# A change to a kernel

A Trainium2 kernel in Tile. Each change is traced through the code before it is run; then its result is given, and at the end why.

## The inputs

From the reference program:

~~~python
D_MODEL = 1024
BATCH = 1
SEQ = 512
DEPTH = 1
D_RNN = D_MODEL // 2
N_RNN_BLOCKS = 8
RNN_BLOCK = D_RNN // N_RNN_BLOCKS
CONV_WIDTH = 4
CONV_LEFT = 2
LRU_C = 8.0
N_ATTN_HEADS = 8
HEAD_DIM = 64
D_ATTN = N_ATTN_HEADS * HEAD_DIM
DILATED_PATTERNS = ((128, 1), (512, 4), (2048, 16))
Q_BLOCK = 128
N_BUCKETS = 32
MAX_DISTANCE = 1024
D_MIX = D_RNN + D_ATTN
D_IN = 2 * D_RNN + 3 * D_ATTN
D_FF = 4 * D_MODEL
EPS = 1e-6
NEG_INF = -1e30
kernel_name = "hybrid_rglru_dilated_attn_block"
_drawn_inputs = setup_inputs
def setup_inputs(seed: int = 0) -> dict:
    key = jax.random.key(seed)
    ks = jax.random.split(key, 24)
    f32 = jnp.float32
    def nrm(k, shape, s):
        return jax.random.normal(k, shape, f32) * s
    def gain(k, shape):
        return 1.0 + 0.02 * jax.random.normal(k, shape, f32)
    def lam(k):
        u = jax.random.uniform(k, (DEPTH, D_RNN), f32, minval=0.9, maxval=0.999)
        s = u ** (1.0 / LRU_C)
        return jnp.log(s) - jnp.log1p(-s)
    return {
        "x": jax.random.normal(ks[0], (BATCH, SEQ, D_MODEL), f32),
        "attn_norm_g": gain(ks[1], (DEPTH, D_MODEL)),
        "w_in": nrm(ks[2], (DEPTH, D_MODEL, D_IN), D_MODEL ** -0.5),
        "conv_w": nrm(ks[3], (DEPTH, CONV_WIDTH, D_RNN), CONV_WIDTH ** -0.5),
        "conv_b": nrm(ks[4], (DEPTH, D_RNN), 0.01),
        "lru_wa_fwd": nrm(ks[5], (DEPTH, N_RNN_BLOCKS, RNN_BLOCK, RNN_BLOCK), RNN_BLOCK ** -0.5),
        "lru_ba_fwd": nrm(ks[6], (DEPTH, D_RNN), 0.01),
        "lru_wx_fwd": nrm(ks[7], (DEPTH, N_RNN_BLOCKS, RNN_BLOCK, RNN_BLOCK), RNN_BLOCK ** -0.5),
        "lru_bx_fwd": nrm(ks[8], (DEPTH, D_RNN), 0.01),
        "lru_lam_fwd": lam(ks[9]),
        "lru_wa_bwd": nrm(ks[10], (DEPTH, N_RNN_BLOCKS, RNN_BLOCK, RNN_BLOCK), RNN_BLOCK ** -0.5),
        "lru_ba_bwd": nrm(ks[11], (DEPTH, D_RNN), 0.01),
        "lru_wx_bwd": nrm(ks[12], (DEPTH, N_RNN_BLOCKS, RNN_BLOCK, RNN_BLOCK), RNN_BLOCK ** -0.5),
        "lru_bx_bwd": nrm(ks[13], (DEPTH, D_RNN), 0.01),
        "lru_lam_bwd": lam(ks[14]),
        "rel_bias": nrm(ks[15], (N_BUCKETS, N_ATTN_HEADS), 0.5),
        "norm_rnn_g": gain(ks[16], (DEPTH, D_RNN)),
        "norm_attn_g": gain(ks[17], (DEPTH, D_ATTN)),
        "w_out": nrm(ks[18], (DEPTH, D_MIX, D_MODEL), D_MIX ** -0.5),
        "mlp_norm_g": gain(ks[19], (DEPTH, D_MODEL)),
        "w_up": nrm(ks[20], (DEPTH, D_MODEL, D_FF), D_MODEL ** -0.5),
        "w_down": nrm(ks[21], (DEPTH, D_FF, D_MODEL), D_FF ** -0.5),
        "final_norm_g": gain(ks[22], (D_MODEL,)),
    }
def setup_inputs(seed=0):
    import zlib
    import numpy as np
    out = dict(_drawn_inputs(seed))
    spreads = {}
    factors = {'lru_ba_fwd': 41.056,
     'lru_bx_fwd': 31.713,
     'lru_ba_bwd': 41.651,
     'lru_bx_bwd': 30.773,
     'norm_rnn_g': 74.933,
     'norm_attn_g': 79.315,
     'mlp_norm_g': 14.172,
     'final_norm_g': 22.615}
    for name, (base, spread) in spreads.items():
        noise = np.random.default_rng([zlib.crc32(name.encode()), seed]).standard_normal(out[name].shape)
        drawn = base * np.exp(spread * noise) if base else spread * noise
        out[name] = __import__('jax').numpy.asarray(drawn.astype(out[name].dtype))
    for name, factor in factors.items():
        out[name] = (out[name] * factor).astype(out[name].dtype)
    return out
~~~

## The kernel

This version passes the check below. Parts that the changes do not touch are left out, as marked.

~~~python
import math
from collections import deque
from contextlib import ExitStack
import numpy as np
import concourse.bass as bass
import concourse.tile as tile
from concourse import mybir
from concourse._compat import with_exitstack
from concourse.masks import make_identity
FT = mybir.dt.float32
FR = mybir.dt.float32r
AF = mybir.ActivationFunctionType
OP = mybir.AluOpType
P = 128
S = 512
D = 1024
KD = D // P
NH = 8
DH = 64
# ... lines 20 to 31 left out
TH = S // 2
NL = 3
WN = 160
NBC = NH * 2 * S // P
NK = TH + WN
# ... lines 37 to 39 left out
for _n, _w in (("w0", 4), ("w1", 4), ("w2", 4), ("w3", 4), ("cb", 4),
# ... lines 41 to 48 left out
QUADS = ((4, 8, 12), (0, 8, 12, 4))
ON_ACT = {(h, f, k) for h in range(2) for f in QUADS[h] if (h, f) != (0, 4) for k in ("21", "22", "t3", "t4")}
OSEQ = ("11", "s2", "s3", "s4", "21", "s1", "22")
# ... lines 52 to 77 left out
@with_exitstack
def hybrid_kernel(ctx: ExitStack, tc, xw0, xw, xn, w_in, w_v, w_out, w_up, w_dn, gates, vecs, bias, fg, out):
    nc = tc.nc
    consts = ctx.enter_context(tc.tile_pool(name="consts", bufs=1))
    big = ctx.enter_context(tc.tile_pool(name="big", bufs=1))
    stream = ctx.enter_context(tc.tile_pool(name="stream", bufs=3))
    work = ctx.enter_context(tc.tile_pool(name="work", bufs=1))
    dram = ctx.enter_context(tc.tile_pool(name="dram", bufs=1, space=bass.MemoryType.DRAM))
    psum = ctx.enter_context(tc.tile_pool(name="psum", bufs=1, space=bass.MemoryType.PSUM))
# ... lines 87 to 95 stand in the diff
        return psum.tile([P, S], FT, name=name, tag=tag, bufs={"pj": 4, "gs": 2, "et": 2}[tag])
    def f(t):
        return t.bitcast(FT)
    vt = consts.tile([P, NVEC], FT, name="vt")
    def vec(n, i):
        return vt[:, VEC[n] + i:VEC[n] + i + 1]
    epsb = consts.tile([P, 1], FT, name="epsb")
    nc.vector.memset(epsb, EPS)
    ident = consts.tile([P, P], FT, name="ident")
    make_identity(nc, ident)
    mhalf = consts.tile([P, 4], FT, name="mhalf")
    nc.gpsimd.memset(mhalf, -0.5)
    warm = consts.tile([P, 1], FT, name="warm")
    act(warm, epsb, AF.Exp)
    pwarm = ps_("pwarm", "et")
    one = nc.const_aps.tensor(1.0, [P, P], FT)
    for _ in range(8):
        nc.tensor.matmul(pwarm[:, :P], lhsT=one, rhs=one, start=True, stop=True)
    def softplus_consts():
        ts, tt = nc.gpsimd.tensor_scalar, nc.gpsimd.tensor_tensor
        lam = vt[:, VEC["lam"]:VEC["lam"] + 8]
        e8, sp, z, z2, pl = [small(n, 8) for n in ("e8", "sp8", "z8", "z28", "pl8")]
        cneg = consts.tile([P, 8], FT, name="cneg")
        chalf = consts.tile([P, 8], FT, name="chalf")
        stt(e8, lam, -1.0, lam, op0=OP.mult, op1=OP.max)
        nc.vector.tensor_scalar(sp, lam, -1.0, 0.0, op0=OP.mult, op1=OP.max)
        yield
        act(e8, e8, AF.Exp, scale=-1.0)
        yield
        nc.vector.tensor_scalar(z, e8, 2.0, None, op0=OP.add)
        nc.vector.reciprocal(z, z)
        tt(z, z, e8, op=OP.mult)
        tt(z2, z, z, op=OP.mult)
        ts(pl, z2, 1.0 / 19, 1.0 / 17, op0=OP.mult, op1=OP.add)
        for c in (15, 13, 11, 9, 7, 5, 3, 1):
            if c == 7:
                yield
            tt(pl, pl, z2, op=OP.mult)
            ts(pl, pl, 1.0 / c, None, op0=OP.add)
        tt(pl, pl, z, op=OP.mult)
        ts(pl, pl, 2.0, None, op0=OP.mult)
        tt(sp, pl, sp, op=OP.add)
        ts(cneg, sp, -LRU_C, None, op0=OP.mult)
        ts(chalf, sp, 0.5 * LRU_C, None, op0=OP.mult)
        yield cneg, chalf
    spc = softplus_consts()
    chunks = []
    chunks.extend([None] * 3)
    chunks.append(w_in[3])
    for ct in range(4, 8):
        chunks.append(w_in[ct])
    for kp in range(4):
        chunks.append(w_v[kp])
    for p in range(4):
        chunks.append(w_in[8 + p])
        chunks.append(w_in[12 + p])
    for n in range(2):
        for q in range(2):
            chunks.append(w_out[0, n, q])
    for n in OSEQ:
        chunks.append(("o", n))
    cu, cq, cd_ = {}, {}, []
    for h in range(2):
        for kind, f0 in up_steps(h):
            if kind == "n":
                cu[h, f0] = len(chunks)
                chunks.append(w_up[h * HF + f0])
            else:
                cq[h, f0, kind] = len(chunks)
                chunks.append((h, kind, f0, "u"))
        cd_.append(len(chunks))
        for a, b in (("11", "s1"), ("s2", "22"), ("s3", "21")):
            for q in range(NQ):
                chunks.extend([(h, a, q), (h, b, q)])
        chunks.extend([(h, "s4", q) for q in range(NQ)])
    C_G, C_V, C_QK, C_WO, C_WA, C_UP = 4, 8, 12, 20, 24, 31
    raws, splits = {}, {}
    st = {"rc": 0}
# ... lines 174 to 189 left out
            r = stream.tile([P, 1024], FT, name="wraw", tag="wraw", bufs=3)
            nc.sync.dma_start(r, source(chunks[i]))
            raws[i] = r
    held, swap = {}, {}
# ... lines 194 to 197 left out
    def conv_hi(i):
        if i < len(chunks):
            i = swap.get(i, i)
            hi = stream.tile([P, 1024], FR, name="whi", tag="whi", bufs=4)
            if i in ON_DVE:
                nc.vector.tensor_copy(hi, raws[i])
            else:
                act(hi, raws[i], AF.Copy)
            splits[i] = (hi,)
    remade = {}
    def remake(i):
        remade[i] = [g_("wlo", FR) for _ in range(2)]
        for n, t in enumerate(remade[i]):
            act(t, raws[i][:, n * S:(n + 1) * S], AF.Copy, scale=-1.0)
        for n, t in enumerate(remade[i]):
            nc.gpsimd.dma_start(f(t), raws[i][:, n * S:(n + 1) * S], accum_op=OP.add)
    def conv_lo(i):
        if i < len(chunks):
            i = swap.get(i, i)
            r = raws.pop(i)
            if i in remade:
                splits[i] += (remade.pop(i),)
                return
            lo = stream.tile([P, 1024], FR, name="wlo", tag="wlo", bufs=4)
            nc.vector.tensor_tensor(lo, r, f(splits[i][0]), op=OP.subtract)
            splits[i] += (lo,)
# ... lines 224 to 226 left out
            if isinstance(c, tuple) and len(c) == 4:
# ... lines 228 to 234 left out
                elif kind in ("t2", "21"):
                    held[kind] = r
                    if len(held) == 2:
                        t = held.pop("t2")
                        nc.vector.tensor_tensor(t, t, held.pop("21"), op=OP.add)
# ... lines 240 to 243 left out
            elif isinstance(c, tuple) and c[1][0] == "s":
                nxt = {"s1": ("s2", "22"), "s2": ("s4", "21")}.get(c[1])
                if nxt:
                    nc.gpsimd.dma_start(r, wblock(c[0], nxt[1], c[2]), accum_op=OP.add)
                    raws[cd_[c[0]] + {"s2": 2 * NQ + 2 * c[2], "s4": 6 * NQ + c[2]}[nxt[0]]] = r
# ... lines 249 to 260 left out
    def mm3(o, a, b, first, last, on=False):
        nc.tensor.matmul(o, lhsT=a[0], rhs=b[0], start=bool(first), stop=False, skip_group_check=on)
        nc.tensor.matmul(o, lhsT=a[0], rhs=b[1], start=False, stop=False, skip_group_check=on)
        nc.tensor.matmul(o, lhsT=a[1], rhs=b[0], start=False, stop=bool(last), skip_group_check=on)
    gwr = {}
    def gate_load(t):
        gwr[t] = g_("gwr", shape=(P, 4 * DH))
        nc.sync.dma_start(gwr[t], gates[t])
    h_hi = big.tile([P, KD, S], FR, name="h_hi", tag="bigA")
# ... lines 270 to 276 stand in the diff
        else:
            xwt.append(work.tile([P, 1024], FT, name="tw", tag="tw", bufs=4)[:, :XW if k else XG + 3 * P])
        if k == 0:
            nc.sync.dma_start(xwt[0][:, :XG], xw0[:, :XG])
            nc.sync.dma_start(xwt[0][:, XG:], xw0[:, XG:])
            nc.gpsimd.tensor_copy(ag, xwt[0][:, S:XG])
            w03 = g_("w03")[:, :P]
            nc.sync.dma_start(w03, w_in[3][:, :P])
        else:
            nc.sync.dma_start(xwt[k], xw[k - 1])
        if k == 6:
            nc.sync.dma_start(vt, vecs)
    sqx = {}
# ... lines 290 to 296 stand in the diff
            nc.vector.tensor_scalar(h_hi[:, k, c:], x[:, c:], g, None, op0=OP.mult)
            if k == 0:
                nc.vector.tensor_copy(hi[:, :2 * P], w[:, :2 * P])
                act(hi[:, 2 * P:3 * P], w[:, 2 * P:], AF.Copy)
            else:
                nc.vector.tensor_copy(hi[:, :3 * P], w)
        else:
            act(h_hi[:, k, :], x, AF.Copy, scale=g)
            act(hi[:, :3 * P], w, AF.Copy)
        stt(h_lo[:, k, :], x, g, f(h_hi)[:, k, :], op0=OP.mult, op1=OP.subtract)
        nc.vector.tensor_tensor(lo[:, :3 * P], w, f(hi)[:, :3 * P], op=OP.subtract)
        if k == 0:
            act(hi[:, 3 * P:], w03, AF.Copy)
            nc.vector.tensor_tensor(lo[:, 3 * P:], w03, f(hi)[:, 3 * P:], op=OP.subtract)
        w3.append((hi, lo))
    def sq(k):
        sqx[k] = g_("sqx")
        act(sqx[k], xwt[k][:, :S], AF.Square)
    def addsq(k):
        nc.vector.tensor_tensor(sqx[0], sqx[0], sqx.pop(k), op=OP.add)
# ... lines 317 to 333 left out
    def wk(c, k):
        if c < 3 or (c, k) == (3, 0):
            return tuple(t[:, c * P:(c + 1) * P] for t in w3[k])
        hi, lo = splits[c]
        return (hi[:, k * P:(k + 1) * P], lo[:, k * P:(k + 1) * P])
    def fan(t, c, n, w):
        base = t[:, c:c + 1]
        return bass.AP(tensor=base.tensor, offset=base.offset, ap=[base.ap[0]] + ([[1, n]] if n > 1 else []) + [[0, w]])
    def rows_of(cols, tag):
        pr = ps_("prow", tag)
        for tt in range(4):
            nc.tensor.transpose(pr[:, tt * P:(tt + 1) * P], cols(tt), ident)
        return pr
    def rstd_cols(ssc, n):
        v = small("rv", 4)
        nc.vector.tensor_scalar(v, ssc, 1.0 / n, EPS, op0=OP.mult, op1=OP.add)
        r = consts.tile([P, 4], FT, name="rcol_%d" % st["rc"])
        st["rc"] += 1
# ... lines 352 to 358 left out
    def turned(ss, tag):
        pc = ps_("pcs", tag)
        for tt in range(4):
# ... lines 362 to 376 left out
    pxr = {t: ps_("pxr", "pj") for t in range(4)}
    for k in range(KD):
        if k < 2:
            for i, (a, b) in enumerate(((0, 0), (0, 1), (1, 0))):
# ... lines 381 to 385 left out
        for t in range(3):
            mm3(pxr[t], wk(t, k), hk(k), False, k == KD - 1)
            if k == KD - 1 and t == 0:
                sqt = turned(sqx[0], "et")
    bt = consts.tile([P, 2 * NBC], FT, name="bt")
    nbd = dram.tile([NH, 2 * S], FT, name="nbd")
    def bias_prep():
        stt(bt[:, :NBC], bt[:, :NBC], -1.0, bt[:, NBC:], op0=OP.mult, op1=OP.subtract)
        nc.gpsimd.dma_start(bass.AP(tensor=nbd.tensor, offset=nbd.offset, ap=[[NBC, P], [1, NBC]]), bt[:, :NBC])
    tws = {}
    def load_tw(h, v):
        t = work.tile([P, 1024], FT, name="tw", tag="tw", bufs=4)[:, :2 * WN + TH + P]
        b = nbd.offset + h * 2 * S
        nc.sync.dma_start(t[:, WN:WN + TH + P], bass.AP(tensor=nbd.tensor, offset=b, ap=[[1, P], [1, TH + P]]))
        k = TH - WN - v
        nc.sync.dma_start(bass.AP(tensor=t.tensor, offset=t.offset, ap=[t.ap[0], [WN + TH + P, 2], [1, WN]]),
                          bass.AP(tensor=nbd.tensor, offset=b + S + k, ap=[[1, P], [P - 1 + v - k, 2], [1, WN]]))
        tws[h, v] = t
    def by_parity(t):
        return t.rearrange("p (s n) -> p s n", s=2)
    def in_turn(t):
        return t.rearrange("p (n s) -> p s n", s=2)
    halves = (slice(0, 64), slice(64, 128))
    xc, gt, gact = {}, {}, {}
    xrt = {}
# ... lines 411 to 417 stand in the diff
        xr, c = xrt.pop(t), xc[t]
# ... lines 419 to 428 stand in the diff
    PG = ("gs", "et", "gs", "et", "pj", "pj", "pj", "gs", "et", "gs", "et", "pj", "pj", "pj", "pj", "gs")
    def lru_gates():
        tags = iter(PG)
        for t in range(4):
            for j in range(2):
                pg = [ps_("pg", next(tags)) for _ in range(2)]
                for d in range(2):
                    for b in range(2):
                        c = slice((2 * d + j) * DH, (2 * d + j + 1) * DH)
                        nc.tensor.matmul(pg[d][halves[b ^ d]], lhsT=gwr[t][halves[b], c], rhs=xc[t][halves[b]], start=True, stop=True)
                for d in range(2):
                    m = 2 * d + j
                    gact[t, m] = g_("ga")
                    act(gact[t, m], pg[d], AF.Sigmoid, bias=vec(("ba0", "bx0", "ba1", "bx1")[m], t))
    def lru_x(t):
        for m, x in ((1, xc[t]), (3, xcs.pop(t))):
# ... lines 445 to 455 stand in the diff
    def lru_sqrt(t):
        for d in range(2):
            act(gact[t, 2 * d], gact[t, 2 * d], AF.Sqrt)
    def lru_gelu(t):
        act(gt[t], gt[t], AF.Gelu_apprx_tanh)
    def scan_ops(t):
        hs = []
        def one(d):
            def pre():
                r, ix, a = gact[t, 2 * d], gact.pop((t, 2 * d + 1)), lru_a[t, d]
                stt(r, a, 1.0, r, op0=OP.add, op1=OP.mult)
                nc.vector.tensor_tensor(ix, ix, r, op=OP.mult)
                hs.append(ix)
            def run():
                r, ix, a = gact.pop((t, 2 * d)), hs.pop(), lru_a.pop((t, d))
# ... lines 471 to 474 left out
                hs.append(r)
            return [pre, run]
        ops = one(0)
        p1, r1 = one(1)
        def pre1():
            keep = hs.pop()
            p1()
            hs.append(keep)
# ... lines 483 to 497 stand in the diff
    ssy = {}
    pend = {}
    def y_sq(y, half):
        t = g_("ysq")
        act(t, y, AF.Square)
        pend.setdefault(half, deque()).append(t)
    def y_add(half):
        q = pend[half].popleft()
# ... lines 506 to 509 left out
    def y_hi(k, y):
        ycat[k] = (g_("yh", FR), g_("yl", FR))
        act(ycat[k][0], y, AF.Copy, scale=vec("yg", k))
    def y_lo(k, y):
        hi, lo = ycat[k]
        stt(lo, y, vec("yg", k), f(hi), op0=OP.mult, op1=OP.subtract)
# ... lines 516 to 520 left out
    def proj_thunks(c, tag, done, fed):
        o = {}
        def mk(k):
            def run():
                if k == 0:
                    o["p"] = ps_("pp", tag)
# ... lines 527 to 537 left out
    def weave(main, sub, first, step):
        for n, th in enumerate(main):
# ... lines 540 to 553 left out
    rstd = row_tile(rcol, "et")
# ... lines 555 to 607 left out
    gsteps = [th for t in range(4) for th in proj_thunks(C_G + t, "et" if t == 1 else "pj", gate_done(t), t > 1)]
    for n, th in enumerate(gsteps):
# ... lines 610 to 612 left out
    vtag = {0: "et", 2: "gs", 3: "gs", 1: "et"}
    vs = big.tile([P, 4, S], FT, name="vs", tag="bigC")
    steps = [(k, tt) for k in range(KD) for tt in (0, 2, 3, 1)]
    for n, (k, tt) in enumerate(steps):
        c = C_V + k // 2
        if k == 0:
            pv[tt] = ps_("pv", vtag[tt])
        hi, lo = splits[c]
        sl = slice((k % 2) * S, (k % 2 + 1) * S)
        tsl = slice(tt * P, (tt + 1) * P)
        mm3(pv[tt], (h_hi[:, k, tsl], h_lo[:, k, tsl]), (hi[:, sl], lo[:, sl]), k == 0, k == KD - 1)
        feed(c, n % 8)
        step(32 + n)
        if k == KD - 1:
            act(vs[:, tt, :], pv[tt], AF.Copy, scale=rcol[:, tt:tt + 1])
    raw, qs_ = {}, {}
    def q_evac(p, pp):
        t = raw[p, 0] = g_("qraw")
        stt(t[:, ::-1], pp, -(DH ** -0.5), rstd, op0=OP.mult, op1=OP.mult)
# ... lines 632 to 635 left out
    def s_hi(p, is_k):
        if is_k:
            pool, tag = (work, "kk") if p % 2 else (big, "bigD")
            kks[p] = pool.tile([P, 2, S + TH], FR, name="kk", tag=tag, bufs=1)
            t = kks[p][:, 0, :S]
        else:
            t = qs_[p, 0] = g_("qh", FR)
        act(t, raw[p, is_k], AF.Copy)
    def s_lo(p, is_k):
        x = raw.pop((p, is_k))
# ... lines 646 to 649 left out
        else:
            t = qs_[p, 1] = g_("ql", FR)
            nc.vector.tensor_tensor(t, x, f(qs_[p, 0]), op=OP.subtract)
    et, en, zs = {}, {}, {}
    psq = {}
    QT = ((1, 0), (1, 1), (0, 0), (0, 1))
    QSEQ = (0, 3, 1, 2)
    def att_s(p, us):
        for u in us:
            psq[p, u] = [ps_("ps", "pj" if u % 2 else "gs") for _ in range(2)]
        for i, (a, b) in enumerate(((0, 0), (0, 1), (1, 0))):
            for u in us:
                qt = QSEQ[u]
                w = {(0, 0): TH + TH - WN, (0, 1): 0, (1, 0): TH - WN, (1, 1): TH}[QT[qt]]
                for e, r in enumerate(halves):
                    nc.tensor.matmul(psq[p, u][e][:, :NK], lhsT=qs_[p, a][r, P * qt:P * qt + P], rhs=kks[p][r, b, w:w + NK], start=i == 0, stop=i == 2)
    def att_e(p, u):
        qt = QSEQ[u]
        par, far = QT[qt]
        v = int(par != far)
        if u == 0:
            en[2 * p], en[2 * p + 1] = {}, {}
            zs[p] = small("zz", 8)
        pss = psq.pop((p, u))
# ... lines 674 to 680 stand in the diff
            act(x, x, AF.Exp, scale=-1.0, bias=mn, accum_out=zs[p][:, 4 * e + qt:4 * e + qt + 1])
            en[h][qt] = t
            if u in (1, 3):
# ... lines 684 to 689 stand in the diff
        oth = [(2 * par + a, (TH + P * hj if a else P * hj)) for a in range(2)]
        return (own + oth, slice(0, NK)) if hj else (oth + own, slice(S - NK, S))
    def att_t(h, jt):
        pt = ps_("pt", "et")
        bs = list(enumerate(blocks(jt)[0]))
# ... lines 695 to 701 stand in the diff
        hj = jt % 2
        qt = blocks(jt)[0][3 if hj else 0][0]
        c = slice(NK - 32, NK) if hj else slice(S - NK, S - NK + 32)
        nc.vector.transpose(et[h, jt][:, c], en[h][qt][:, c])
        if jt == 3:
            del en[h]
    def av_parts(jt):
        par, hj = jt // 2, jt % 2
        c = blocks(jt)[1]
        if par == hj:
            return [(c, c)]
        if hj:
            return [(slice(0, TH), slice(TH, S)), (slice(TH, NK), slice(0, WN))]
        return [(slice(TH, S), slice(0, TH)), (slice(S - NK, TH), slice(S - WN, S))]
    pav, zrow = {}, {}
    zd = dram.tile([4, 32, P], FT, name="zd")
    def att_z(p):
        rz, zt = [work.tile([P, 32], FT, name=n, tag="zt", bufs=3) for n in ("rz", "zt")]
        z = zs.pop(p)
        nc.vector.reciprocal(rz.rearrange("p (e r q) -> p e r q", e=2, r=4),
                             bass.AP(tensor=z.tensor, offset=z.offset, ap=[z.ap[0], [4, 2], [0, 4], [1, 4]]))
        nc.vector.transpose(zt, rz)
        nc.sync.dma_start(bass.AP(tensor=zd.tensor, offset=zd.offset + 32 * P * p, ap=[[32, 4], [P, 32], [1, 32]]), zt)
    def att_zd(p):
        zrow[p] = g_("zrow")
        for e in range(2):
            nc.sync.dma_start(zrow[p][halves[e]], bass.AP(tensor=zd.tensor, offset=zd.offset + 32 * P * p + 4 * S * e, ap=[[0, 16], [S, 4], [1, S]]))
    def att_y(p):
        y_add(1)
    at, osum, osp, yat = {}, {}, {}, {}
    tl, tr = slice(0, TH), slice(TH, S)
    def o_tiles(n):
        if n not in osp:
            osp[n] = (g_("oh", FR), g_("ol", FR))
# ... lines 736 to 740 left out
    def o_lo(n, k):
        hi, lo = osp[n]
        c = slice(k * TH, (k + 1) * TH)
        nc.vector.tensor_tensor(lo[:, c], o_src(n, k), f(hi)[:, c], op=OP.subtract)
# ... lines 745 to 749 left out
    def o_sum(n, k):
# ... lines 751 to 754 left out
        if n == "s1":
            nc.vector.tensor_tensor(o, at[k + 2][:, tr], a[:, tr], op=OP.subtract)
        elif n == "s2":
            stt(o, a[:, tl], -1.0, osum["s1", k], op0=OP.mult, op1=OP.subtract)
        elif n == "s3":
            nc.vector.tensor_tensor(o, a[:, tl], a[:, tr], op=OP.subtract)
        else:
            stt(o, osum["s2", k], -1.0, at[k + 2][:, tl], op0=OP.mult, op1=OP.subtract)
    def o_part(w, tt, k):
        if w in ("21", "s4"):
# ... lines 765 to 774 stand in the diff
                    a = slice(64 * e, 64 * e + 64)
                    h = 2 * p + e
                    nc.tensor.matmul(pav[p][a, co], lhsT=vs[:, jt, h * DH:(h + 1) * DH], rhs=et[h, jt][:, ci],
                                     start=jt == 0 and i == 0, stop=jt == 3 and i == len(parts) - 1, skip_group_check=True)
            for e in range(2):
                del et[2 * p + e, jt]
        if 3 in jts:
            y = g_("yp")
            nc.vector.tensor_tensor(y[:, ::-1], pav.pop(p), zrow.pop(p), op=OP.mult)
            yat[p] = y
            if p == 3:
                att_a(p)
            if p != 2:
                att_q(p)
            if p < 2:
                att_a(p)
# ... lines 791 to 793 left out
        at[p] = g_("at")
        act(at[p], yat[p], AF.Copy, scale=vec("yg", 4 + p))
    def q_thunks(p, is_k, tag="pj"):
        c = C_QK + 2 * p + is_k
        o = {}
        def mk(k):
            def run():
                if k == 0:
                    o["p"] = ps_("pqk", tag)
# ... lines 803 to 808 left out
    x1, x1n = {}, {}
    def wo_thunks():
# ... lines 811 to 814 left out
        def mk(b, n, tt, k):
            def run():
                if k == 0:
                    pw[n, tt] = ps_("pwo", "pj")
                o = pw[n, tt]
                hi, lo = splits[C_WO + 2 * n + k // 2]
                sl, tsl = slice((k % 2) * S, (k % 2 + 1) * S), slice(tt * P, (tt + 1) * P)
                mm3(o, [t[:, tsl] for t in ycat[k]], (hi[:, sl], lo[:, sl]), k == 0, k == 3)
# ... lines 823 to 833 left out
        st["wo"] = lambda tt: end(1, tt)
        return [mk(b, *o) for b, o in enumerate(order)]
    KSPLIT = {7: s_hi, 8: s_lo}
    for n, th in enumerate(q_thunks(0, 0) + q_thunks(0, 1)):
# ... lines 838 to 843 left out
    def fill(n):
        for _ in range(n):
# ... lines 846 to 858 left out
    def load_x():
        xb = big.tile([P, KD, S], FT, name="x1", tag="bigA")
        ws = big.tile([P, 4, 1024], FT, name="ws", tag="bigB")
        b12, b22, b21, s1 = [ws[:, i, :] for i in range(4)]
        tt = nc.vector.tensor_tensor
        def chunk(n, t):
            raws[C_WA + OSEQ.index(n)] = t
# ... lines 866 to 870 left out
        def sum1():
            tt(s1, b12, raws[C_WA], op=OP.add)
        def sum2():
            t = work.tile([P, 1024], FT, name="tw", tag="tw", bufs=4)
            tt(t, s1, b22, op=OP.add)
            chunk("s2", t)
            t4 = work.tile([P, 1024], FT, name="tw", tag="tw", bufs=4)
            chunk("s4", t4)
            more[1].append(lambda: tt(t4, t, b21, op=OP.add))
        def sum3():
            tt(b12, b12, b22, op=OP.add)
        for n, t in (("s3", b12), ("22", b22), ("21", b21), ("s1", s1)):
# ... lines 883 to 885 left out
        more.append([x_in(1, 0)])
        more.append([w_in(b22, "22")])
        more.append([sum1, x_in(2, 0), x_in(3, 0), w_in(b21, "21")])
        more.append([sum2, x_in(0, 1)])
        more.append([sum3, x_in(1, 1)])
        more.append([x_in(2, 1), x_in(3, 1)])
        more.append([emit_dma])
        more.append([emit_dma])
        more.append([emit_dma])
# ... lines 895 to 898 left out
    def hi(t):
        return lambda: y_hi(t, yrnn[t])
    def lo(t):
        return lambda: y_lo(t, yrnn.pop(t))
# ... lines 903 to 910 left out
    plan = {(0, 0, 0): [end(0)], (0, 0, 2): [sq_(0), add], (0, 0, 3): [end(1)],
# ... lines 912 to 915 left out
            (1, 3, 0): [sq_(3)], (1, 3, 2): [hi(0)], (1, 3, 3): [add, hi(1)], (2, 0, 2): [rnn_cols],
            (2, 0, 0): [lo(0), lo(1)], (2, 0, 4): [hi(2)],
            (2, 1, 2): [hi(3)], (2, 1, 4): [lo(2)], (2, 2, 3): [lo(3)]}
    for i in range(3):
        for key, (is_k, fn) in {(0, 2): (0, s_hi), (1, 0): (0, s_lo), (2, 2): (1, s_hi), (3, 0): (1, s_lo)}.items():
            plan.setdefault((i,) + key, []).append(lambda fn=fn, a=(i + 1, is_k): fn(*a))
    def beside(*key):
        for e in plan.pop(key, ()):
            e()
    for n in range(PRE):
        if n == 0:
            s_hi(0, 1)
            s_lo(0, 1)
        fill(1)
    assert not scans
    for key, fs in (((4, 1, 2), [(att_a, 2), (o_sum, "s1", 0), (o_sum, "s2", 0), (o_sum, "s3", 0), (o_sum, "s3", 1), (o_sum, "22", 0)]),
                    ((4, 2, 0), [(o_hi, "s2", 0), (o_hi, "11", 0)]), ((4, 2, 2), [(o_lo, "s2", 0), (o_lo, "11", 0)]),
                    ((4, 3, 0), [(att_q, 2), (o_hi, "11", 1), (o_hi, "s3", 0), (o_hi, "s3", 1)]), ((4, 3, 2), [(o_lo, "11", 1), (o_lo, "s3", 0)]),
# ... lines 934 to 968 stand in the diff
                        att_y(p)
                beside(i, u, 2)
# ... lines 971 to 976 stand in the diff
    def load_t(half, n, f0):
        t = work.tile([P, 1024], FT, name="tw", tag="tw", bufs=4)
        nc.sync.dma_start(t, ublock(half, "12", f0))
        for b in {"t1": ("11",), "t2": ("11", "22"), "t3": ()}[n]:
            nc.gpsimd.dma_start(t, ublock(half, b, f0), accum_op=OP.add)
        raws[cq[half, f0, n]] = t
    hb, hm, po = {}, {}, {}
    OEND = {"11": (0, 0), "21": (0, 0), "s1": (1, 1), "22": (0, 1), "s2": (0, 1), "s3": (1, 1), "s4": (1, 0)}
    def wo_m(w, tt, k):
        b, tag = {"21": ("c", "pj"), "s1": ("b", "pj"), "22": ("b", "pj")}.get(w, ("a", "et"))
        new = w in ("11", "21", "s1")
        if new and tt == 0 and k == 0:
            po[b] = [ps_("pwo", tag) for _ in range(2)]
        hi, lo = splits[C_WA + OSEQ.index(w)]
        sl = slice(k * S, (k + 1) * S)
        mm3(po[b][tt], o_part(w, tt, k), (hi[:, sl], lo[k] if isinstance(lo, list) else lo[:, sl]), k == 0 and new, k == 1, True)
    def wo_x(w, tt):
        b = {"21": "c", "s1": "b", "22": "b"}.get(w, "a")
# ... lines 995 to 1001 stand in the diff
            hb["h"] = big.tile([P, KD, S], FR, name="h2h", tag="bigB")
            hb["l"] = [t[:, j, :] for c in ("bigC", "bigD") for t in (big.tile([P, KD // 2, S], FR, name="h2l", tag=c),) for j in range(KD // 2)]
        pt = ps_("pxt", tag)
        n, j = k // 4, k % 4
        for tt in range(4):
            nc.tensor.transpose(pt[:, tt * P:(tt + 1) * P], x1n[tt, n][:, j * P:(j + 1) * P], ident)
        act(hb["h"][:, k, :], pt, AF.Copy, scale=vec("mg", k))
        hm[k] = g_("hm")
        act(hm[k], pt, AF.Copy, scale=vec("mg", k))
# ... lines 1011 to 1014 left out
    att_av(3, range(4))
    fill(1)
    o_sum("s1", 1)
    o_sum("s2", 1)
    o_hi("s2", 1)
    remake(C_WA + OSEQ.index("s4"))
# ... lines 1021 to 1024 left out
    remake(C_WA + OSEQ.index("21"))
    fill(len(fillers))
    nrc = consts.tile([P, 4], FT, name="nrc")
# ... lines 1028 to 1030 left out
    BES = {w: cv(i + 3) for i, w in enumerate(OSEQ)}
    BES["11"].update({1: lambda: (o_lo("s2", 1), o_hi2(1), remake(C_WA + OSEQ.index("s1"))), 3: lambda: (st["wo"](2), o_lo2(0))})
    BES["s2"].update({1: lambda: conv_lo(C_WA + 3), 2: lambda: o_hi("s1", 1), 3: lambda: (conv_lo(C_WA + 4), o_lo2(1))})
    BES["s3"][3] = lambda: (conv_lo(C_WA + 5), st["wo"](3))
    BES["s4"].update({1: lambda: (o_lo("s1", 0), o_sum("22", 1)), 2: lambda: o_hi("22", 1)})
    BES["21"].update({1: lambda: o_lo("s1", 1), 3: lambda: conv_lo(C_WA + 7)})
    BES["s1"].update({1: lambda: (o_lo("22", 0), o_lo("22", 1), h2_t(0, "gs")), 2: lambda: h2_t(1, "gs"), 3: lambda: (conv_lo(C_WA + 8), h2_l(0))})
    BES["22"].update({1: lambda: (h2_t(2, "gs"), h2_l(1)), 2: lambda: (h2_t(3, "gs"), conv_lo(C_WA + 9)), 3: lambda: (h2_l(2), h2_l(3))})
    for w in OSEQ:
# ... lines 1040 to 1046 left out
        if w in ("s3", "s4", "21"):
            load_t(0, {"s3": "t1", "s4": "t2", "21": "t3"}[w], 4)
    h2h, h2l = hb["h"], hb["l"]
    ssn = {}
    r2 = {}
    def x1_sq(tt, n):
        s = small("ssn", 1)
        scr = g_("scr")
        act(scr, x1n[tt, n], AF.Square, accum_out=s)
        ssn[tt, n] = s
        if n == 1:
            r = consts.tile([P, 1], FT, name="r2_%d" % tt)
            nc.vector.tensor_tensor(r, ssn[tt, 0], s, op=OP.add)
# ... lines 1060 to 1066 stand in the diff
        p = q % (HF // 4)
        if q < HF // 4 or not all((x, t) in rb_done for x in (p, q) for t in range(2)):
# ... lines 1069 to 1076 stand in the diff
            stt(s4, s2, -1.0, a12, op0=OP.mult, op1=OP.subtract)
            opdone.add(p)
        opq.append(lambda: nc.vector.tensor_tensor(e, a22, a21, op=OP.subtract))
        opq.append(lambda: stt(s2, a11, -1.0, e, op0=OP.mult, op1=OP.subtract))
        opq.append(lambda: nc.vector.tensor_tensor(s3, a11, a21, op=OP.subtract))
        opq.append(end)
    opq = deque()
    def op_next():
        if opq:
            opq.popleft()()
    rb_done = set()
    def up_evac(ff, p):
        q, c = ff // 2, slice((ff % 2) * TH, (ff % 2 + 1) * TH)
        for t in range(2):
            if (q, t) not in rb:
                rb[q, t] = g_("a")
            act(rb[q, t][:, c], p[:, t * TH:(t + 1) * TH], AF.Relu)
        if ff % 2:
            for t in range(2):
                nc.vector.tensor_tensor(rb[q, t], rb[q, t], rb[q, t], op=OP.mult)
                rb_done.add((q, t))
            up_pair(q)
    SUMS = ("t1", "t2", "t3", "22")
    hsd = [dram.tile([P, 1024], FT, name="hsd%d" % i) for i in range(4)]
    hsum, hsp = {}, {}
    left, right = slice(0, TH), slice(TH, S)
    def h_sums(k):
# ... lines 1104 to 1107 left out
        a, b = hm.pop(k), hm.pop(k + 4)
        e, s2, s3, s4 = [hsum[n, m][:, c] for n in SUMS]
        nc.vector.tensor_tensor(e, b[:, right], a[:, right], op=OP.subtract)
        stt(s2, a[:, left], -1.0, e, op0=OP.mult, op1=OP.subtract)
        nc.vector.tensor_tensor(s3, a[:, left], a[:, right], op=OP.subtract)
        stt(s4, b[:, left], -1.0, s2, op0=OP.mult, op1=OP.subtract)
        if k % 2:
            for i, n in enumerate(SUMS):
                nc.sync.dma_start(hsd[i][:, m * S:(m + 1) * S], hsum[n, m])
    HSEQ = [(n, m) for n in ("t1", "t2", "22", "t3") for m in range(2)]
    HJ = 20
    FGP = ((0, 32, 64, 128), (0, 32, 64, 96, 128))
    def h_load(i):
        n, m = HSEQ[i]
        if i == 6:
            st["hs"] = big.tile([P, 2, S], FT, name="hs", tag="bigA")
        hsum[n, m] = st["hs"][:, i - 6, :] if i >= 6 else g_("hs")
        nc.sync.dma_start(hsum[n, m], hsd[SUMS.index(n)][:, m * S:(m + 1) * S])
    def h_hi(n, m):
        hsp[n, m] = (g_("hh", FR), g_("hl", FR))
        act(hsp[n, m][0], hsum[n, m], AF.Copy)
    def h_lo(n, m):
        nc.vector.tensor_tensor(hsp[n, m][1], hsum.pop((n, m)), f(hsp[n, m][0]), op=OP.subtract)
    def h_part(kind, k):
        if kind in SUMS:
            c = slice((k % 2) * TH, (k % 2 + 1) * TH)
            return [x[:, c] for x in hsp[kind, k // 2]]
        k, c = {"11": (k, left), "21": (k + 4, left), "t4": (k + 4, right)}[kind]
        return [h2h[:, k, c], h2l[k][:, c]]
    pend_sq = deque()
    def quad_evac(kind, f0, bank, keep, on_act):
        q = f0 // 2
        a, b, c = bank["a"], bank.get("b"), bank.get("c")
# ... lines 1141 to 1144 left out
        key = {"t3": (q + 1, 1), "21": (q, 0), "t4": (q, 1), "22": (q + 1, 0)}.get(kind)
        if key is None:
            return
        r = rb[key] = g_("a")
        if kind == "t4":
            act(r, a, AF.Relu)
        else:
            x, y = {"t3": (keep.get("t1"), a), "21": (keep.get("11"), b), "22": (keep.get("t2"), c)}[kind]
# ... lines 1153 to 1166 left out
        if on_act:
            pend_sq.append((st["step"] - (kind == "t4"), squared))
        else:
            squared()
    def a_parts(w, q):
        return {"11": lambda: rb[q, 0], "21": lambda: rb[q + HF // 4, 0], "s4": lambda: rb[q + HF // 4, 1]}.get(w, lambda: opa[w, q])()
    def a_hi(w, q):
        if w == "s1":
            t = work.tile([P, 1024], FR, name="tw", tag="tw", bufs=4)
            hi, lo = t[:, :S], t[:, S:]
        else:
            hi, lo = g_("ah", FR), g_("al", FR)
        act(hi, a_parts(w, q), AF.Copy)
        opsplit[w, q] = (hi, lo)
    def a_lo(w, q):
        hi, lo = opsplit[w, q]
        nc.vector.tensor_tensor(lo, a_parts(w, q), f(hi), op=OP.subtract)
        if w in ("s1", "s2", "s3", "22"):
            del opa[w, q]
        elif w == "11":
            del rb[q, 0]
        elif w == "21":
            del rb[q + HF // 4, 0]
        else:
            del rb[q + HF // 4, 1]
    sso, xf = {}, {}
    def fin_half(tt, n):
        s = small("sso", 1)
        scr = g_("scr")
        act(scr, x1n[tt, n], AF.Square, accum_out=s)
# ... lines 1197 to 1204 left out
    def fin(tt):
        r = rfs.pop(tt)
# ... lines 1207 to 1211 left out
        stt(o, x1n[tt, 0], r, fgt[0], op0=OP.mult, op1=OP.mult)
        nc.sync.dma_start(out_rows(tt)[:, 0:S], o)
    def fin_left(tt, p):
        x, sa, b = x1n[tt, 0], small("sso", 1), small("rf", 1)
# ... lines 1216 to 1221 left out
    def fin_right(tt, p, b):
        x, sb, r = x1n[tt, 0], small("sso", 1), small("rf", 1)
# ... lines 1224 to 1229 left out
        o = work.tile([P, D], FT, name="tw", tag="tw", bufs=4)
# ... lines 1231 to 1236 left out
    def fin_other(tt):
# ... lines 1238 to 1240 left out
        if tt == 3:
            t = work.tile([P, D], FT, name="tw", tag="tw", bufs=4)
# ... lines 1243 to 1245 left out
        nc.vector.tensor_tensor(xf[tt], x1n[tt, 1], fgt[1], op=OP.mult)
    def load_s1(half, ts, qs=range(NQ)):
        for q in qs:
# ... lines 1249 to 1252 left out
    def load_s3(half, q):
        t = work.tile([P, 1024], FT, name="tw", tag="tw", bufs=4)
        nc.sync.dma_start(t, wblock(half, "12", q))
        nc.gpsimd.dma_start(t, wblock(half, "22", q), accum_op=OP.add)
        raws[cd_[half] + 4 * NQ + 2 * q] = t
    ts = None
    nr2 = {}
    for half in range(2):
# ... lines 1261 to 1266 stand in the diff
        if half == 0:
            start = 3
            pu = [ps_("pu", "pj") for _ in range(start)]
            for k in range(KD):
                if k == 1:
                    for j in range(4, 8):
                        h2_t(j, "gs" if j < 6 else "et")
                        h2_l(j)
# ... lines 1275 to 1292 left out
        def scale_neg():
            nonlocal ts
            ts = big.tile([P, NQ, 1024], FT, name="ts", tag="bigA")
            for tt in range(4):
                nr2[tt] = consts.tile([P, 1], FT, name="nr2_%d" % tt)
# ... lines 1298 to 1302 left out
        def up_tile(ff, late=()):
            p = ps_("pu", "pj")
# ... lines 1305 to 1316 left out
        def up_step(kind, f0, late):
            bank, keep = banks.setdefault(f0, {}), keeps.setdefault(f0, {})
            x = {"t1": "c", "22": "c", "21": "b"}.get(kind, "a")
            if x not in bank:
                bank[x] = ps_("pu", {"a": "pj" if (half, f0) == (1, 0) else "gs", "b": "pj", "c": "et"}[x])
            c = cq[half, f0, kind]
            hi, lo = splits[c]
            for n in range(8):
                e, k = n // 4, n % 4
                sl = slice(n * P, (n + 1) * P)
                mm3(bank[x][:, e * TH:(e + 1) * TH], (hi[:, sl], lo[:, sl]), h_part(kind, k),
                    n == 0 and kind in ("11", "t1", "21"), n == 7, True)
                feed(c, n)
                if n == 3 and pend_sq and pend_sq[0][0] < st["step"] - 1:
# ... lines 1331 to 1353 left out
        qs = QUADS[half]
# ... lines 1355 to 1397 left out
        def dmm(j, dst, tt, k2, c=slice(0, S), new=False):
            _, w, q = seq[j]
            hi, lo = splits[cd + j]
# ... lines 1401 to 1416 left out
        for j in range(7 * NQ):
            _, w, q = seq[j]
# ... lines 1419 to 1483 left out
def kernel(**inputs):
# ... lines 1485 to 1524 left out
    for n, arr in arrs.items():
        feed["in_%s_dram" % n] = arr
        args.append(nc.dram_tensor("in_%s_dram" % n, arr.shape, mybir.dt.from_np(arr.dtype),
                                   kind="ExternalInput").ap())
    args.append(nc.dram_tensor("out_0_dram", (S, D), FT, kind="ExternalOutput").ap())
# ... lines 1530 to 1533 left out
~~~

## The check

Each version is built for the chip and then run in the instruction-level simulator with its race detector on. The run must end, and the outputs must be finite and agree with the reference within bounds. A version can fail by a data race, a semaphore race, a deadlock, NaN or inf, wrong values, a read of memory that it has not written, or a refusal by the build. The simulator fills memory that was never written with NaN and refuses most reads of bytes that still belong to an earlier tile. Tile gives a tile its slot at its first write; tiles of one tag take their slots in the order in which the code first writes them, while other ready work may be reordered; a deadlock over slots is found when the kernel is built. The race detector takes semaphore waits and drains, with what follows from them, as order. Queue order serves between TensorE's matmuls and transposes, except in the row-tile case below; on another engine it does not order a compute instruction's write after an earlier compute instruction's read, whatever the distance. It also counts as data races, when nothing orders them, two engines on one PSUM bank and 32-partition quadrant, reads included; two matmuls from different row tiles of one tiling mode into one bank and quadrant; and two Pool instructions in which different Q7 cores both read or both write the same 16 partitions, the cores being counted from each operand's start partition. A wait on an engine's compute instruction covers its earlier compute instructions. Most reads of SBUF or PSUM bytes last written under another tensor's name are refused, padding included.

## Change 1, to the kernel above

~~~diff
--- before.py
+++ after.py
@@ -87,9 +87,13 @@
     ctx.enter_context(tc.manual_schedule(engines={nc.tensor.engine, nc.scalar.engine, nc.vector.engine, nc.gpsimd.engine}))
     act = nc.scalar.activation
     stt = nc.vector.scalar_tensor_tensor
-    NG = 42
+    NG = 25
     def g_(name, dt=FT, shape=(P, S)):
         return work.tile(list(shape), dt, name=name, tag="g", bufs=NG)
+    def box(name, dt=FT):
+        return work.tile([P, 8, S], dt, name=name, tag="g8", bufs=2)
+    def twin(name):
+        return work.tile([P, 2, S], FT, name=name, tag="g2", bufs=2)
     def small(name, w):
         return work.tile([P, w], FT, name=name, tag="sm%d" % w, bufs=8)
     def ps_(name, tag):
@@ -270,7 +274,7 @@
     h_lo = big.tile([P, KD, S], FR, name="h_lo", tag="bigB")
     XW, XG = S + 3 * P, S + KD
     ag = consts.tile([P, KD], FT, name="ag")
-    xwt, w3 = [], []
+    xwt, w3, w3b = [], [], []
     for k in range(KD):
         if 4 <= k < 7:
             xwt.append(stream.tile([P, 1024], FT, name="wraw", tag="wraw", bufs=3)[:, :XW])
@@ -290,7 +294,9 @@
     def cvx(k):
         x, w = xwt[k][:, :S], xwt[k][:, S if k else XG:]
         g = ag[:, k:k + 1] if k else xwt[0][:, S:S + 1]
-        hi, lo = g_("w3h", FR), g_("w3l", FR)
+        if k == 0:
+            w3b.extend([box("w3h", FR), box("w3l", FR)])
+        hi, lo = [t[:, k, :] for t in w3b]
         if k < 2:
             c = (2 * P, 3 * P)[k]
             act(h_hi[:, k, :c], x[:, :c], AF.Copy, scale=g)
@@ -411,7 +417,9 @@
     def conv_a(t, pp):
         xr = g_("xr")
         nc.vector.tensor_tensor(in_turn(xr), by_parity(pp), by_parity(rstd), op=OP.mult)
-        c = g_("xc")
+        if t == 0:
+            xcb.append(box("xc"))
+        c = xcb[0][:, t, :]
         act(c, xr, AF.Identity, scale=vec("w2", t), bias=vec("cb", t))
         xrt[t], xc[t] = xr, c
     def conv_b(t):
@@ -419,10 +427,9 @@
         stt(c[:, 2:], xr[:, :S - 2], vec("w0", t), c[:, 2:], op0=OP.mult, op1=OP.add)
         stt(c[:, 1:], xr[:, :S - 1], vec("w1", t), c[:, 1:], op0=OP.mult, op1=OP.add)
         stt(c[:, :S - 1], xr[:, 1:], vec("w3", t), c[:, :S - 1], op0=OP.mult, op1=OP.add)
-        xcs[t] = swapped("xcs", c)
-    xcs = {}
-    def swapped(name, t):
-        o = g_(name)
+        xcs[t] = swapped(xcb[0][:, 4 + t, :], c)
+    xcs, xcb = {}, []
+    def swapped(o, t):
         for b in range(2):
             nc.sync.dma_start(o[halves[1 - b]], t[halves[b]])
         return o
@@ -445,11 +452,13 @@
             o = gact[t, m]
             nc.vector.tensor_tensor(o, o, x, op=OP.mult)
         del gwr[t], xc[t]
-    lru_a, lru_t = {}, {}
+    lru_a, lab = {}, []
     def lru_exp(t):
+        if not lab:
+            lab.append(box("la"))
         for d in range(2):
             r = gact[t, 2 * d]
-            a = g_("la")
+            a = lab[0][:, 2 * t + d, :]
             act(a, r, AF.Exp, scale=cneg[:, d * 4 + t:d * 4 + t + 1])
             act(r, r, AF.Tanh, scale=chalf[:, d * 4 + t:d * 4 + t + 1])
             lru_a[t, d] = a
@@ -483,15 +492,15 @@
             hs[0], hs[1] = hs[1], hs[0]
         def keep_hs():
             r1()
-            hs[1] = swapped("hs", hs[1])
+            hs[1] = swapped(g_("hs"), hs[1])
             scanned[t] = hs
         return ops + [pre1, keep_hs]
     scanned = {}
     def scan_ops_end(t):
         def both():
             hs, g = scanned.pop(t), gt.pop(t)
-            nc.vector.tensor_tensor(hs[0], hs[0], hs[1], op=OP.add)
-            nc.vector.tensor_tensor(by_parity(g), by_parity(g), in_turn(hs[0]), op=OP.mult)
+            nc.gpsimd.tensor_tensor(hs[0], hs[0], hs[1], op=OP.add)
+            nc.gpsimd.tensor_tensor(by_parity(g), by_parity(g), in_turn(hs[0]), op=OP.mult)
             yrnn[t] = g
         return both
     ycat = {}
@@ -674,7 +683,7 @@
         c0 = (WN + P) * far
         for e in range(2):
             h = 2 * p + e
-            t = g_("e")
+            t = ez[far][:, e, :] if p < 3 or u < 2 else g_("e")
             mn = small("mn", 1)
             x = t[:, :NK] if far else t[:, S - NK:]
             nc.vector.tensor_tensor_reduce(x, pss[e][:, :NK], tws[h, v][:, c0:c0 + NK], 1.0, 3.0e38, OP.add, OP.min, mn)
@@ -684,6 +693,25 @@
                 del tws[h, v]
         if u == 3:
             del qs_[p, 0], qs_[p, 1], kks[p]
+    ez = [twin("e") for _ in range(2)]
+    nc.gpsimd.memset(ez[0][:, :, :S - NK], 0.0)
+    nc.gpsimd.memset(ez[1][:, :, NK:], 0.0)
+    POS = (0, 2, 3, 1)
+    turn, eb = {}, {}
+    def at_(t, off, *dims):
+        return bass.AP(tensor=t.tensor, offset=t.offset + off, ap=[list(t.ap[0])] + [list(d) for d in dims])
+    def att_d(p, u):
+        if u == 0:
+            turn[p] = box("turn")
+        qt = QSEQ[u]
+        nc.vector.transpose(at_(turn[p], P // 4 * POS[qt], [P, 8], [1024, 4], [1, 32]), ez[QT[qt][1]])
+    def att_m(p):
+        t, b = turn.pop(p), box("ett")
+        t, b = [x.rearrange("p (a c) n -> p a (c n)", c=2) for x in (t, b)]
+        for i in range(4):
+            for j in range(4):
+                nc.sync.dma_start(b[32 * j:32 * j + 32, i, :], t[32 * i:32 * i + 32, j, :])
+        eb[p] = b
     def blocks(jt):
         par, hj = jt // 2, jt % 2
         own = [(2 * (1 - par) + a, (P * hj if a else TH + P * hj)) for a in range(2)]
@@ -695,7 +723,9 @@
         bs.pop(3 if jt % 2 else 0)
         for i, (qt, k) in bs:
             nc.tensor.transpose(pt[:, i * P:(i + 1) * P], en[h][qt][:, k:k + P], ident)
-        t = et[h, jt] = g_("ett")
+        if "t" not in et:
+            et["t"] = box("ett")
+        t = et[h, jt] = et["t"][:, 4 * (h % 2) + jt, :]
         c = slice(bs[0][0] * P, (bs[2][0] + 1) * P)
         act(t[:, c], pt[:, c], AF.Copy)
     def att_c(h, jt):
@@ -765,10 +795,32 @@
             c = slice((w == "s4") * TH + tt * P, (w == "s4") * TH + (tt + 1) * P)
             return [t[:, c] for t in osp[k]]
         return [t[:, k * TH + tt * P:k * TH + (tt + 1) * P] for t in osp[w]]
+    def ev_parts(p, e, jt):
+        b, o = eb[p], pav[p][64 * e:64 * e + 64]
+        h0 = 1 - jt % 2
+        for n, qs in enumerate(((0, 3), (1, 2))):
+            c = 512 * e + P * (jt if n == 0 else (jt + 2) % 4) + 64 * n
+            d = P * (qs[1] - qs[0])
+            if jt not in qs:
+                yield at_(b, c, [1024, 4], [1, 64]), at_(o, P * qs[0], [32, 4], [d, 2], [1, 32])
+            else:
+                a0 = 3 * h0
+                yield at_(b, c + 1024 * a0, [1, 64]), at_(o, P * qs[0] + 32 * a0, [d, 2], [1, 32])
+                k = 1 - qs.index(jt)
+                a1 = 1 - h0
+                yield at_(b, c + 1024 * a1 + 32 * k, [1024, 3], [1, 32]), at_(o, P * qs[k] + 32 * a1, [1, 96])
     def att_av(p, jts):
         if 0 in jts:
-            pav[p] = ps_("pav", "gs" if p else "pj")
-        for jt in jts:
+            pav[p] = ps_("pav", "gs" if p == 3 else "et")
+        if p < 3:
+            for jt in jts:
+                for i, parts in enumerate(zip(ev_parts(p, 0, jt), ev_parts(p, 1, jt))):
+                    for e, (x, o) in enumerate(parts):
+                        h = 2 * p + e
+                        nc.tensor.matmul(o, lhsT=vs[:, jt, h * DH:(h + 1) * DH], rhs=x,
+                                         start=jt == 0 and i == 0, stop=jt == 3 and i == 2, skip_group_check=True)
+            del eb[p]
+        for jt in jts if p == 3 else ():
             parts = av_parts(jt)
             for i, (ci, co) in enumerate(parts):
                 for e in range(2):
@@ -934,35 +986,33 @@
                     ((4, 3, 4), [(att_y, 2), (o_lo, "s3", 1), (o_hi2, 0), (o_hi, "s1", 0), (o_hi, "22", 0)])):
         plan[key] = [op(*a) for a in fs]
     FILL = {(3, 0): (1, 1, 1, 0), (3, 1): (1, 1, 1, 0), (3, 2): (1, 1, 1, 0), (4, 0): (0, 1, 0, 0), (4, 1): (0, 1, 0, 1), (4, 2): (0, 1, 0, 0), (4, 3): (0, 1, 0, 0)}
-    AVS = {(2, 2): (0,), (4, 0): (1, 2)}
+    AVS = {(1, 2): (0,), (2, 2): (1,), (3, 2): (2,)}
     with tc.manual_schedule(engines={nc.sync.engine}):
         for i in range(5):
             for u in range(4):
                 if i < 4:
-                    if i == 2 and u == 2:
-                        att_av(0, range(4))
+                    for p in AVS.get((i, u), ()):
+                        att_av(p, range(4))
                     if u % 2 == 0:
                         att_s(i, (u, u + 1))
                     if u == 2 and i < 3 or u == 0 and i:
                         for e in range(2):
                             load_tw(2 * (i + u // 2) + e, u // 2)
-                if i >= 1:
+                if i == 4:
                     att_t(2 * i - 2, u)
                     att_t(2 * i - 1, u)
                 if i < 4:
                     att_e(i, u)
-                if i >= 1:
+                if i == 4:
                     att_c(2 * i - 2, u)
                     att_c(2 * i - 1, u)
                 if u == 0 and i >= 1:
                     att_z(i - 1)
-                for p in AVS.get((i, u), ()) if i == 4 else ():
-                    att_av(p, range(4))
                 beside(i, u, 0)
                 fill(FILL.get((i, u), (1, 1, 1, 1))[0])
                 beside(i, u, 1)
                 fill(FILL.get((i, u), (1, 1, 1, 1))[1])
-                if u == (1 if i == 4 else 2) and i >= 1:
+                if u == 1 and i >= 1:
                     att_zd(i - 1)
                 for p in AVS.get((i, u), ()):
                     if p != 2:
@@ -971,6 +1021,10 @@
                 fill(FILL.get((i, u), (1, 1, 1, 1))[2])
                 beside(i, u, 3)
                 fill(FILL.get((i, u), (1, 1, 1, 1))[3])
+                if i < 3:
+                    att_d(i, u)
+                    if u == 3:
+                        att_m(i)
                 add_x()
                 beside(i, u, 4)
     assert not plan and not more
@@ -995,7 +1049,11 @@
         i, n = OEND[w]
         g = 2 * i + tt
         if w in ("s4", "21", "s1", "22"):
-            x1n[g, n] = g_("x1n")
+            if n == 0 and tt == 0:
+                st["x1n"] = twin("x1n")
+            if w == "s1" and tt == 0:
+                st["x1k"] = work.tile([P, 3, S], FT, name="x1n", tag="kk", bufs=1)
+            x1n[g, n] = st["x1n"][:, tt, :] if n == 0 else g_("x1n") if g == 1 else st["x1k"][:, g and g - 1, :]
         stt(x1n.get((g, n), x1[g, n]), po[b][tt], (nrc if n else rc[1])[:, g:g + 1], x1[g, n], op0=OP.mult, op1=OP.add)
     def h2_t(k, tag):
         if not hb:
@@ -1060,7 +1118,7 @@
             nc.vector.tensor_scalar(r, r, 1.0 / D, EPS, op0=OP.mult, op1=OP.add)
             nc.vector.reciprocal(r, r)
             r2[tt] = r
-    rb, opa, opsplit, opdone = {}, {}, {}, set()
+    rb, opa, opsplit, opdone, opb = {}, {}, {}, set(), []
     def h2k(k):
         return (h2h[:, k, :], h2l[k])
     def up_pair(q):
@@ -1069,8 +1127,10 @@
             if q >= HF // 4 or not all((p + HF // 4, t) in rb_done for t in range(2)):
                 return
             q = p + HF // 4
-        for n in ("s1", "s2", "s3", "22"):
-            opa[n, p] = g_("as")
+        if not opb:
+            opb.extend([box("as"), box("as")])
+        for n, m in enumerate(("s1", "s2", "s3", "22")):
+            opa[m, p] = opb[n // 2][:, 4 * (n % 2) + p, :]
         a11, a21, a12, a22 = rb[p, 0], rb.pop((p, 1)), rb[q, 0], rb[q, 1]
         e, s2, s3, s4 = [opa[n, p] for n in ("s1", "s2", "s3", "22")]
         def end():
@@ -1261,6 +1321,7 @@
         c0, cd = cu.get((half, 0)), cd_[half]
         rb_done.clear()
         opdone.clear()
+        opb.clear()
         seq = chunks[cd:cd + 7 * NQ]
         todo = deque((w, q) for _, w, q in seq)
         start = 0
~~~

### Trace

1. Hunks in order.
- `NG` 42→25. New tags: `g8` (2 × [P,8,S]) and `g2` (2 × [P,2,S]).
- `w3h`/`w3l` become slices of two boxes.
- `xc` and `xcs` share one box, and `la` takes another.
- `swapped` now receives its destination. The sum and gate product in `scan_ops_end` move to `nc.gpsimd`.
- Attention for p<3: scores go to `ez`, through `att_d` (32×32 transposes into `turn`), `att_m` (16 DMAs into `ett`) and new matmul parts in `ev_parts`. Pair 3 keeps the old path.
- `pav` tags, `AVS` and the `att_zd` time change.
- `x1n` goes to two twins, the `kk` tag and one `g` tile. `as` goes to two boxes, with `opb` cleared per half.

2. Space. Does the growth fit? `g` loses 17 × 2 KiB = 34; `g8` adds 32 and `g2` adds 8, so the net is +6 KiB. The printed large tags are:
- big 16+16+8+8 = 48
- stream 12+16+16 = 44
- `tw` 16, `kk` 6
- `g` 50, `g8` 32, `g2` 8

These come to 204 KiB = 208896 bytes. The Trainium skill's SBUF page gives about 208 KiB usable, which leaves about 3,900 bytes. Small items are `ident` 512, `bt` 512, `zt` 384, three `sm` tags near 768, about twenty 32-byte constants at 640, and `vt` a few hundred: about 3.1 KB. It fits narrowly; constants in unprinted lines cannot be added.

3. `g8` order. First writes go w3h, w3l, xc, la, turn0, ett0, turn1, ett1, turn2, ett2, ett (p=3), as, as, as, as. Can any wait on its own successor?
- xc needs a w3 slot, freed by the x projection's matmuls, which need no xc.
- turn0 comes at (0,0), after `assert not scans`, so xc and la have had their readers issued.
- ett0 comes at (0,3). turn1 at (1,0) needs turn0 freed by the DMAs of `att_m(0)`.
- ett1 at (1,3) needs ett0 freed by `att_av(0)` at (1,2); ett2 at (2,3) needs `att_av(1)` at (2,2). ett for p=3 at (4,0) takes the slot of turn2.

Every release is issued before the claim that needs it.

4. `att_d` layout. Input column e·512 + 128·kt + 32·a + r of `ez[far]` is block 16e+4kt+a. The output dims `[P, 8], [1024, 4], [1, 32]` place it at 128·(4e+kt) + 1024·a + 32·POS[qt] + c. After the block transpose, partition 32i+r holds query 32i+c and key 128kt+32a+r. `att_m` copies `t[32i.., j]` to `b[32j.., i]`: partition 32j+r is then the key within its tile, and index i is the query group. All 128 partitions of all four i are written, for four POS values, so `ett` is full.

5. `ev_parts` against `blocks`. Positions 0,1 hold qt 0,3 and positions 2,3 hold qt 1,2, matching `64 * n`. From `blocks`, jt=0 uses column tile 0 for qt 0 and 3, and tile 2 for qt 1 and 2. The code gives jt and (jt+2)%4, which agrees; jt=1 and jt=2 agree likewise.
- jt=0: h0=1, a0=3. qt 0 and 3 get queries 96–127, and then k=1 gives qt 3 queries 0–95. The old path kept columns 96–511, so qt 0 had its last 32.
- jt=1: a0=0. qt 1 and 2 get queries 0–31, and then qt 2 gets 32–127. The old `slice(0,NK)` ended with 32 of qt 1.
- jt=3: qt 0 is full, with the first 32 of qt 3.

The old block transpose of 32 columns could be right only if the dropped corner weights are zero, so dropping them changes nothing.

6. Unwritten bytes in `ez`? far=0 writes columns 96–511, far=1 writes 0–415. The rest is set by `nc.gpsimd.memset(ez[0][:, :, :S - NK], 0.0)` and its twin, and no later line writes those columns. Pair 3 at u<2 reuses `ez` after `att_d(2, ·)`, and `x1n` takes the slots only after pair 3's transposes.

7. Accumulation bits. `zip` yields three parts per jt. `start=jt == 0 and i == 0` clears the bank in the 64 partitions of each e; later parts overwrite where the bit is clear and add where it is set, as the PSUM page states. qt 0 columns 0–95 are first written at jt=1, on clear bits. The K=128 operands use one row tile, so no row-tile conflict arises. `pav` on `et` does not compete with `att_t`, which now runs only at i=4. Operand and output differ in dim split (4×64 against 4×2×32) with equal counts, 256; whether the builder wants equal shapes is not printed.

8. `zrow`. `att_zd(i-1)` at u=1 precedes `att_av(i-1)` at u=2, so `zrow.pop(p)` finds its tile. `att_y` runs for 0 and 1 through `AVS`, and for 2 at plan (4,3,4), after `att_q` at (4,3,0).

9. Pool sums. Operands are SBUF, two inputs, all starting at partition 0, so each Q7 core reuses its own partitions. Tile orders the DMA into `hs[1]`.

10. `x1n`. s4 makes a twin for g=2,3 and 21 makes one for g=0,1. s1 makes the `kk` tile, g=2→1 and g=3→2; then 22 puts g=0→0, and g=1 goes to `g`. No overlap, and 6 KiB equals the `kk` size. `as` index 4·(n%2)+p with p<4 is distinct; the second half's boxes follow the first half's `a_lo`.

11. Are 25 `g` slots enough? LRU: gact 16, gt 4, gwr 4, rstd 1 come to 25, not all held at once, where the old code also held xc, xcs and la. MLP: `hsp` 16, one `x1n`, leaving 8 for `rb`. If three quads ran strictly one after another with all `hsp` live, `rb` would want 10 or 11 before the last quad, that is 27 or 28, and evacuations could stall on slots that only later matmuls free. If steps are interleaved, `hsp` is released earlier and 25 can do. `up_steps` and the `quad_evac` lines are left out, so this stays open. It is the main doubt.

12. Weighing. The layout, zero fill, bits, tag order and x1n placement all close. The possible faults left are a slot deadlock in `g` at build, then a builder rule on access-pattern shapes. The riskiest new access is the matmul read of `ett` in `ev_parts`, closed by `b[32 * j:32 * j + 32, i, :], t[32 * i:32 * i + 32, j, :]`. The forecast is a pass, with deadlock as the nearest alternative.

Verdict before the run: it passes the check (chance of passing: 62 in 100).

### Result

The version deadlocked.

~~~text
DeadlockException: Deadlock detected!
Tile hs_3784 (needed by I-3785, InstDMACopy from kernel.py::1185) is waiting for a slot of tag 'bigA' of pool 'big' (bufs=1); all of that tag's slots are held by ts_2742.
Tile v_2683 (needed by I-2684, InstActivation from kernel.py::1203) is waiting for a slot of tag 'g' of pool 'work' (bufs=25); all of that tag's slots are held by a_2308, a_2310, a_2322, a_2324, a_2534, a_2576, a_2610, hh_2275, hh_2300, hh_2330, hh_2353, hh_2372, hh_2405, hh_2421, hh_2450, hl_2276, hl_2301, hl_2331, hl_2354, hl_2373, hl_2406, hl_2422, hl_2451, v_2649, x1n_2136.
Tile wraw_2705 (needed by I-2706, InstDMACopy from kernel.py::195) is waiting for a slot of tag 'wraw' (without tag= or offset=, a tile's tag is its name) of pool 'stream' (bufs=3); all of that tag's slots are held by wraw_2442, wraw_2558, wraw_2672.
If the tiles on a line above must be live at the same time, raise bufs= for their tag or give some of them another tag.
  line 1591, in kernel: with _tile.TileContext(nc) as tc:
~~~

## Trying a fix

Step 11 found this fault. The 25 `g` slots hold seven `a`, eight `hh`, eight `hl`, `v_2649` and `x1n_2136`, so `v_2683` waits. Half of each `as` box idles until the last quad; a repair must lend that room to `t1` and `t2` parts, avoiding extra SBUF.

~~~diff
--- before.py
+++ after.py
@@ -1119,5 +1119,5 @@
             nc.vector.reciprocal(r, r)
             r2[tt] = r
-    rb, opa, opsplit, opdone, opb = {}, {}, {}, set(), []
+    rb, opa, opsplit, opdone, opb = {}, {}, {}, set(), {}
     def h2k(k):
         return (h2h[:, k, :], h2l[k])
@@ -1128,8 +1128,8 @@
                 return
             q = p + HF // 4
-        if not opb:
-            opb.extend([box("as"), box("as")])
+        if p // 2 not in opb:
+            opb[p // 2] = box("as")
         for n, m in enumerate(("s1", "s2", "s3", "22")):
-            opa[m, p] = opb[n // 2][:, 4 * (n % 2) + p, :]
+            opa[m, p] = opb[p // 2][:, 4 * (p % 2) + n, :]
         a11, a21, a12, a22 = rb[p, 0], rb.pop((p, 1)), rb[q, 0], rb[q, 1]
         e, s2, s3, s4 = [opa[n, p] for n in ("s1", "s2", "s3", "22")]
@@ -1185,5 +1185,12 @@
         nc.sync.dma_start(hsum[n, m], hsd[SUMS.index(n)][:, m * S:(m + 1) * S])
     def h_hi(n, m):
-        hsp[n, m] = (g_("hh", FR), g_("hl", FR))
+        if n in ("t1", "t2"):
+            i = st.get("h8n", 0) % 4
+            st["h8n"] = i + 1
+            if i == 0:
+                st["h8"] = box("hh8", FR)
+            hsp[n, m] = (st["h8"][:, 2 * i, :], st["h8"][:, 2 * i + 1, :])
+        else:
+            hsp[n, m] = (g_("hh", FR), g_("hl", FR))
         act(hsp[n, m][0], hsum[n, m], AF.Copy)
     def h_lo(n, m):
~~~

Eight split tiles leave `g`, so the 25 tiles in the message become 17. Pairs 0 and 1 take one `as` box; pairs 2 and 3 take the other only after the last quad's `t1` and `t2` matmuls, which free the split box. SBUF does not grow. The risk is the second half: its split box needs the first half's box for pairs 0 and 1 to be released, and the left-out down steps likely, but not surely, order that. Chance of passing: 66 in 100.

The patched version passed the check.

The run confirms that the build orders all instructions and the outputs agree; it ran in the simulator, not on a chip. The patch cures the slot shortage. The `as` box of pairs 2 and 3 now waits for the reads of `t1` and `t2`; whether that gives up any overlap depends on the step order in `up_steps`, which is left out. "a repair must lend that room" is too strong: fewer live `g` tiles by another route would do. That `st["h8n"]` gets four such calls per half rests on left-out lines.

## Why change 1 failed

Tiles that are live together need a slot each; the rule comes from the message. `h_part` hands the same `hsp` to all quads, so its tiles stay until the last quad has read them. The later quads' results need slots that only those reads can release. Before the change, `NG = 42` protected these lines.

On a chip. The build stops while the instructions are being ordered, so no program exists and nothing reaches a chip.

The trace in hindsight. Step 11 found the place and counted up to 28 tiles, but then let "If steps are interleaved, `hsp` is released earlier and 25 can do" keep the forecast at a pass. It never tested how far interleaving could go.

The printed code limits it. `QUADS[0]` is `(4, 8, 12)`, so blocks 0 to 3 go through `up_evac` and take four `a` tiles: 16+1+4 = 21, leaving four slots. Each quad writes four more (`r = rb[key] = g_("a")`). A quad's `t1` needs bank "c", tag `et`, which has two buffers, so the third quad likely cannot start `t1` before the first has emptied that bank. One quad's results alone fill `g`, before any temporary is counted.

Step 3 checked the first writes and the releases of `g8`, and the messages report no fault there. Which halves of the `as` boxes stand idle is a further question, and that is the room that the patched version uses.

To carry over. When a change shrinks a shared tag, count every tile of it that must be live together in each later phase, temporaries included, and use the PSUM buffer counts to test whether interleaving can really release any of them earlier.
